# A change to a kernel

A Trainium2 kernel in Tile. Each change is traced through the code before it is run; then its result is given, and at the end why.

## The reference

~~~python
import jax, jax.numpy as jnp
from jax import lax
import numpy as np
D_MODEL = 1024
BATCH = 1
SEQ = 1024
DEPTH = 2
DEC_BATCH = 1
DEC_SEQ = 256
PAST_LEN = 128
GRID_W = 64
N_MEM = 256
D_MIX = 2 * D_MODEL
GROUP_W = D_MIX // 4
HEAD_DIM = 64
N_HEADS = GROUP_W // HEAD_DIM
N_KV_HEADS = 2
Q_PER_KV = N_HEADS // N_KV_HEADS
ROPE_PAIRS = HEAD_DIM // 4
ROPE_THETA = 10000.0
Q_BLOCK = 128
N_FOURIER_GROUPS = 4
FOURIER_W = GROUP_W // N_FOURIER_GROUPS
N_SGU_HEADS = 4
SGU_W = GROUP_W // N_SGU_HEADS
CHUNK = 128
N_MEM_HEADS = 4
MEM_HEAD_DIM = GROUP_W // N_MEM_HEADS
EPS = 1e-6
SPLIT_SIZES = (GROUP_W, N_KV_HEADS * HEAD_DIM, N_KV_HEADS * HEAD_DIM, GROUP_W,
               GROUP_W, GROUP_W, GROUP_W, GROUP_W, GROUP_W, GROUP_W, GROUP_W)
IN_W = sum(SPLIT_SIZES)
SPLIT_POINTS = tuple(int(v) for v in np.cumsum(SPLIT_SIZES)[:-1])
kernel_name = "hybrid_parallel_group_encoder"
def rms_norm(x, g):
    xf = x.astype(jnp.float32)
    y = xf * lax.rsqrt(jnp.mean(xf * xf, axis=-1, keepdims=True) + EPS)
    return (y * g.astype(jnp.float32)).astype(x.dtype)
def axial_rope_tables(S):
    rows = S // GRID_W
    row = jnp.broadcast_to(jnp.arange(rows, dtype=jnp.float32)[:, None], (rows, GRID_W)).reshape(S)
    col = jnp.broadcast_to(jnp.arange(GRID_W, dtype=jnp.float32)[None, :], (rows, GRID_W)).reshape(S)
    inv = ROPE_THETA ** (-jnp.arange(ROPE_PAIRS, dtype=jnp.float32) / ROPE_PAIRS)
    ang = jnp.stack([row[:, None] * inv, col[:, None] * inv], axis=1)
    return jnp.cos(ang), jnp.sin(ang)
def apply_axial_rope(x, cos, sin):
    B, S, H, _ = x.shape
    xr = x.astype(jnp.float32).reshape(B, S, H, 2, 2, ROPE_PAIRS)
    x1, x2 = xr[..., 0, :], xr[..., 1, :]
    c = cos[None, :, None]
    s = sin[None, :, None]
    out = jnp.stack([x1 * c - x2 * s, x2 * c + x1 * s], axis=-2)
    return out.reshape(B, S, H, HEAD_DIM).astype(x.dtype)
def self_attention(q, k, v):
    B, S = q.shape[0], q.shape[1]
    nblk = S // Q_BLOCK
    scale = HEAD_DIM ** -0.5
    qb = q.reshape(B, nblk, Q_BLOCK, N_KV_HEADS, Q_PER_KV, HEAD_DIM).transpose(1, 0, 2, 3, 4, 5)
    def one_block(qblk):
        s = jnp.einsum('bqkgd,bskd->bkgqs', qblk, k, preferred_element_type=jnp.float32) * scale
        p = jax.nn.softmax(s, axis=-1)
        return jnp.einsum('bkgqs,bskd->bqkgd', p.astype(v.dtype), v)
    o = lax.map(one_block, qb)
    return o.transpose(1, 0, 2, 3, 4, 5).reshape(B, S, N_HEADS * HEAD_DIM)
def fourier_mix(a, w_f):
    B, S, _ = a.shape
    ag = a.astype(jnp.float32).reshape(B, S, N_FOURIER_GROUPS, FOURIER_W)
    f = jnp.fft.fft2(ag, axes=(1, 3), norm='ortho').real
    y = jnp.einsum('bsgc,gcd->bsgd', f, w_f.astype(jnp.float32))
    return y.reshape(B, S, GROUP_W).astype(a.dtype)
def spatial_gating(u, vv, v_g, w_s, b_s):
    B, S, _ = u.shape
    vh = rms_norm(vv.reshape(B, S, N_SGU_HEADS, SGU_W), v_g)
    vc = vh.reshape(B, S // CHUNK, CHUNK, N_SGU_HEADS, SGU_W)
    sp = jnp.einsum('hpq,bnqhc->bnphc', w_s, vc) + b_s.T[None, None, :, :, None]
    return u * sp.reshape(B, S, GROUP_W)
def memory_attention(cq, mem, mem_g, w_mem_kv):
    B, S, _ = cq.shape
    kv = rms_norm(mem, mem_g) @ w_mem_kv
    mk, mv = jnp.split(kv, 2, axis=-1)
    M = mem.shape[1]
    mk = mk.reshape(B, M, N_MEM_HEADS, MEM_HEAD_DIM)
    mv = mv.reshape(B, M, N_MEM_HEADS, MEM_HEAD_DIM)
    qh = cq.reshape(B, S, N_MEM_HEADS, MEM_HEAD_DIM)
    s = jnp.einsum('bshd,bmhd->bhsm', qh, mk, preferred_element_type=jnp.float32) * (MEM_HEAD_DIM ** -0.5)
    p = jax.nn.softmax(s, axis=-1)
    o = jnp.einsum('bhsm,bmhd->bshd', p.astype(mv.dtype), mv)
    return o.reshape(B, S, GROUP_W)
def hybrid_layer(x, mem, cos, sin, pre_g, w_in, q_g, k_g, w_f, v_g, w_s, b_s, mem_g, w_mem_kv, w_out, post_g):
    B, S, _ = x.shape
    h = rms_norm(x, pre_g)
    z = h @ w_in
    (aq, ak, av, ag, fa, fg, su, sv, sg, mq, mg) = jnp.split(z, SPLIT_POINTS, axis=-1)
    q = rms_norm(aq.reshape(B, S, N_HEADS, HEAD_DIM), q_g)
    k = rms_norm(ak.reshape(B, S, N_KV_HEADS, HEAD_DIM), k_g)
    v = av.reshape(B, S, N_KV_HEADS, HEAD_DIM)
    q = apply_axial_rope(q, cos, sin)
    k = apply_axial_rope(k, cos, sin)
    o_att = self_attention(q, k, v) * jax.nn.silu(ag)
    o_four = fourier_mix(fa, w_f) * jax.nn.silu(fg)
    o_sgu = spatial_gating(su, sv, v_g, w_s, b_s) * jax.nn.silu(sg)
    o_mem = memory_attention(mq, mem, mem_g, w_mem_kv) * jax.nn.silu(mg)
    o = jnp.concatenate([o_att, o_four, o_sgu, o_mem], axis=-1) @ w_out
    return x + rms_norm(o, post_g)
def trunk(x, mem, pre_norm_g, w_in, q_norm_g, k_norm_g, w_fourier, sgu_norm_g, w_spatial,
          b_spatial, mem_norm_g, w_mem_kv, w_out, post_norm_g):
    cos, sin = axial_rope_tables(x.shape[1])
    for l in range(DEPTH):
        x = hybrid_layer(x, mem, cos, sin, pre_norm_g[l], w_in[l], q_norm_g[l], k_norm_g[l],
                         w_fourier[l], sgu_norm_g[l], w_spatial[l], b_spatial[l],
                         mem_norm_g[l], w_mem_kv[l], w_out[l], post_norm_g[l])
    return x
def setup_inputs(seed: int = 0) -> dict:
    key = jax.random.key(seed)
    ks = jax.random.split(key, 17)
    f32 = jnp.float32
    nrm = lambda k, shp, s: jax.random.normal(k, shp, f32) * s
    gain = lambda k, shp: 1.0 + 0.02 * jax.random.normal(k, shp, f32)
    return {
        "x_prompt": nrm(ks[0], (BATCH, SEQ, D_MODEL), 1.0),
        "x_sample": nrm(ks[1], (DEC_BATCH, DEC_SEQ, D_MODEL), 1.0),
        "mem_prompt": nrm(ks[2], (BATCH, N_MEM, D_MODEL), 1.0),
        "mem_sample": nrm(ks[3], (DEC_BATCH, N_MEM, D_MODEL), 1.0),
        "pre_norm_g": gain(ks[4], (DEPTH, D_MODEL)),
        "w_in": nrm(ks[5], (DEPTH, D_MODEL, IN_W), D_MODEL ** -0.5),
        "q_norm_g": gain(ks[6], (DEPTH, HEAD_DIM)),
        "k_norm_g": gain(ks[7], (DEPTH, HEAD_DIM)),
        "w_fourier": nrm(ks[8], (DEPTH, N_FOURIER_GROUPS, FOURIER_W, FOURIER_W), FOURIER_W ** -0.5),
        "sgu_norm_g": gain(ks[9], (DEPTH, N_SGU_HEADS, SGU_W)),
        "w_spatial": nrm(ks[10], (DEPTH, N_SGU_HEADS, CHUNK, CHUNK), CHUNK ** -0.5),
        "b_spatial": nrm(ks[11], (DEPTH, N_SGU_HEADS, CHUNK), 0.02),
        "mem_norm_g": gain(ks[12], (DEPTH, D_MODEL)),
        "w_mem_kv": nrm(ks[13], (DEPTH, D_MODEL, 2 * GROUP_W), D_MODEL ** -0.5),
        "w_out": nrm(ks[14], (DEPTH, D_MIX, D_MODEL), D_MIX ** -0.5),
        "post_norm_g": gain(ks[15], (DEPTH, D_MODEL)),
    }
def reference(x_prompt, x_sample, mem_prompt, mem_sample, pre_norm_g, w_in, q_norm_g, k_norm_g,
              w_fourier, sgu_norm_g, w_spatial, b_spatial, mem_norm_g, w_mem_kv, w_out, post_norm_g):
    y_prompt = trunk(x_prompt, mem_prompt, pre_norm_g, w_in, q_norm_g, k_norm_g, w_fourier,
                     sgu_norm_g, w_spatial, b_spatial, mem_norm_g, w_mem_kv, w_out, post_norm_g)
    y_sample = trunk(x_sample, mem_sample, pre_norm_g, w_in, q_norm_g, k_norm_g, w_fourier,
                     sgu_norm_g, w_spatial, b_spatial, mem_norm_g, w_mem_kv, w_out, post_norm_g)
    return (y_prompt, y_sample)
_drawn_inputs = setup_inputs
def setup_inputs(seed=0):
    import zlib
    import numpy as np
    out = dict(_drawn_inputs(seed))
    spreads = {}
    factors = {'q_norm_g': 8.0,
     'k_norm_g': 8.0,
     'sgu_norm_g': 3.386,
     'b_spatial': 3.215,
     'mem_norm_g': 8.0}
    for name, (base, spread) in spreads.items():
        noise = np.random.default_rng([zlib.crc32(name.encode()), seed]).standard_normal(out[name].shape)
        drawn = base * np.exp(spread * noise) if base else spread * noise
        out[name] = __import__('jax').numpy.asarray(drawn.astype(out[name].dtype))
    for name, factor in factors.items():
        out[name] = (out[name] * factor).astype(out[name].dtype)
    return out
~~~

## The kernel

This version passes the check below. Parts that the changes do not touch are left out, as marked.

~~~python
from contextlib import ExitStack
import numpy as np
import concourse.bass as bass
import concourse.tile as tile
from concourse import mybir
from concourse._compat import with_exitstack
F32 = mybir.dt.float32
F32R = mybir.dt.float32r
AF = mybir.ActivationFunctionType
ALU = mybir.AluOpType
AX = mybir.AxisListType
P = 128
DEPTH = 2
D = 1024
KC = D // P
SEQ = 1024
DEC = 256
NMEM = 256
NT = (SEQ + DEC) // P
HD = 64
EPS = 1e-6
GROUPS = ((0, 512), (512, 512), (1024, 256))
N_C4, N_C2 = 20, 8
SLAB_SV = (0, 3)
SLAB_SGU = (1, 2, 4, 5)
SLAB_FOUR = (6, 7, 8, 9)
SLAB_MEM = (10, 11, 12, 13)
SLAB_KV, SLAB_Q = 14, (15, 16)
SLAB_AG = (17, 18)
N_SLAB = 19
def group_of(t):
    g = t // 4
    return g, t - 4 * g
class Stream:
    def __init__(self):
        self.now = 0.0
        self.pending = []
        self.n = 0
    def later(self, delay, fn):
        self.n += 1
        self.pending.append((self.now + delay, self.n, fn))
        self.pending.sort(key=lambda e: e[:2])
    def tick(self, cost):
        self.now += cost
        while self.pending and self.pending[0][0] <= self.now:
            self.pending.pop(0)[2]()
    def drain(self):
        while self.pending:
            self.now = max(self.now, self.pending[0][0])
            self.pending.pop(0)[2]()
    def until(self, done):
        while not done():
            self.now = max(self.now, self.pending[0][0])
            self.pending.pop(0)[2]()
# ... lines 55 to 65 left out
):
    nc = tc.nc
    sb = ctx.enter_context(tc.tile_pool(name="sb", bufs=1))
    ps = ctx.enter_context(tc.tile_pool(name="ps", bufs=1, space=bass.MemoryType.PSUM))
    nid = [0]
    def uid(s):
        nid[0] += 1
        return f"{s}{nid[0]}"
    def a16(shape, dt=F32R):
        return sb.tile(shape, dt, tag="a16", bufs=4, name=uid("a16_"))
    def a8(shape, dt=F32R):
        return sb.tile(shape, dt, tag="a8", bufs=2, name=uid("a8_"))
    def c4(shape, dt=F32):
        return sb.tile(shape, dt, tag="c4", bufs=N_C4, name=uid("c4_"))
    def c2(shape, dt=F32):
        return sb.tile(shape, dt, tag="c2", bufs=N_C2, name=uid("c2_"))
    def wr(shape):
        return sb.tile(shape, F32, tag="wr", bufs=3, name=uid("wr_"))
    def ws(shape):
        return sb.tile(shape, F32R, tag="ws", bufs=2, name=uid("ws_"))
    def st(shape, tag="st", bufs=16):
        return sb.tile(shape, F32, tag=tag, bufs=bufs, name=uid("st_"))
    def mm(shape):
        return ps.tile(shape, F32, tag="mm", bufs=4, name=uid("mm_"))
    def s2(shape):
        return ps.tile(shape, F32, tag="s2", bufs=2, name=uid("s2_"))
    def fv(t):
        return t.bitcast(F32)
    S = Stream()
    PASSES = ((0, 0), (0, 1), (1, 0))
    T512, T256, TT = 0.216, 0.109, 0.109
    ident = sb.tile([P, P], F32, name="ident")
    nc.sync.dma_start(ident, c_ident)
    mhalf = sb.tile([P, 8], F32, name="mhalf")
    nc.vector.memset(mhalf, -0.5)
    def dram(name, shape):
        return tc.dram_tile(shape, F32, name=name)
    def bcast(src, n):
        return src.unsqueeze(0).to_broadcast([P, n])
    def split(hi, lo, src):
        nc.scalar.copy(hi, src)
        nc.vector.tensor_tensor(lo, src, fv(hi), ALU.subtract)
    def rstd_of(ss, n, count):
        m = st([P, n])
        nc.gpsimd.tensor_scalar(m, ss, 1.0 / count, EPS, ALU.mult, ALU.add)
        r = st([P, n])
        nc.gpsimd.tensor_tensor(r, m, mhalf[:, :n], ALU.pow)
        return r
    def load_split(src, shape):
        w = ws([P, 2] + shape)
        half = shape[0] // 2
        for i in range(2):
            s = slice(i * half, (i + 1) * half)
            raw = wr([P, half] + shape[1:])
            nc.sync.dma_start(raw, src[:, s])
            split(w[:, 0, s], w[:, 1, s], raw)
        return w
    slabs = []
    for l in range(DEPTH):
        if l == 0:
            slabs += [(("mem", m, i), w_mem_kv[m, i], [KC, 256]) for m in range(DEPTH) for i in range(4)]
        slabs += [(("in", l, i), w_in[l, i], [KC, 256]) for i in range(N_SLAB)]
        slabs += [(("out", l, q, h), w_out[l, q, h], [4, 512]) for q in (2, 1, 3, 0) for h in range(2)]
    held = {}
    nxt = [0]
    def prefetch():
        if nxt[0] < len(slabs):
            key, src, shape = slabs[nxt[0]]
            held[key] = load_split(src, shape)
            nxt[0] += 1
    def slab(*key):
        if key not in held:
            prefetch()
        w = held.pop(key)
        prefetch()
        return w
    def norm_rows(x_sb, gb):
        xs = c4([P, D])
        ss = st([P, 1])
        nc.scalar.activation(xs, x_sb, AF.Square, accum_out=ss)
        r = rstd_of(ss, 1, D)
        nc.vector.scalar_tensor_tensor(xs, x_sb, r, gb, ALU.mult, ALU.mult)
        return xs
    def transpose_rows(xs):
        pt = s2([P, KC, P])
        for k in range(KC):
            nc.tensor.transpose(pt[:, k, :], xs[:, k * P:(k + 1) * P], ident)
        return pt
    class HT:
        def __init__(self):
            self.t = []
            for g, (t0, n) in enumerate(GROUPS):
                alloc = a16 if n == 512 else a8
                self.t.append((alloc([P, KC, n]), alloc([P, KC, n])))
            self.ready = set()
        def put(self, t, xs):
            g, tt = group_of(t)
            hi, lo = self.t[g]
            s = slice(tt * P, (tt + 1) * P)
            pt = transpose_rows(xs)
            nc.scalar.copy(hi[:, :, s], pt)
            nc.vector.tensor_tensor(lo[:, :, s], pt, fv(hi)[:, :, s], ALU.subtract)
            self.ready.add(t)
            S.tick(8 * TT)
        def need(self, t0, t1):
            S.until(lambda: all(t in self.ready for t in range(t0, t1)))
    def proj_cols(w, c, hT, g):
        t0, n = GROUPS[g]
        hT.need(t0 // P, (t0 + n) // P)
        acc = mm([P, 512])
        i = 0
        for k in range(KC):
            for a, b in PASSES:
                nc.tensor.matmul(
                    acc[:, :n], w[:, a, k, c * P:(c + 1) * P], hT.t[g][b][:, k, :],
                    start=i == 0, stop=i == 3 * KC - 1)
                i += 1
        return acc
    def proj_rows(w, t, hT):
        g, tt = group_of(t)
        hT.need(t, t + 1)
        acc = mm([P, 512])
# ... lines 188 to 195 left out
    def cols_cost(g):
        return 24 * (T512 if g < 2 else T256)
    ROWS_COST = 24 * T256
    def gate(acc_ap, out_ap, n):
        nc.scalar.activation(out_ap, acc_ap, AF.Tanh, scale=0.5)
        nc.vector.scalar_tensor_tensor(out_ap, out_ap, 1.0, acc_ap, ALU.add, ALU.mult)
    mk_d = [dram(f"mk{l}", [P, 4, 512]) for l in range(DEPTH)]
    mv_d = [dram(f"mv{l}", [P, 4, 512]) for l in range(DEPTH)]
    def memory_kv(l):
        gb = c4([P, D])
        nc.sync.dma_start(gb, bcast(mem_g[l], D))
        mT = [[c4([P, 2, 512], F32R) for _ in range(4)] for _ in range(2)]
        done = set()
        def put(mt, xs):
            pt = transpose_rows(xs)
            s = slice(mt * P, (mt + 1) * P)
            for k in range(4):
                split(mT[0][k][:, :, s], mT[1][k][:, :, s], pt[:, 2 * k:2 * k + 2, :])
            done.add(mt)
            S.tick(8 * TT)
        for mt in range(4):
            src = mem_prompt if mt < 2 else mem_sample
            x_sb = c4([P, D])
            nc.sync.dma_start(x_sb, src[(mt % 2) * P:(mt % 2 + 1) * P, :])
            xs = norm_rows(x_sb, gb)
            S.later(0 if l == 0 else 6, lambda mt=mt, xs=xs: put(mt, xs))
        yield
        for i in range(2):
            w = slab("mem", l, i)
            S.until(lambda: len(done) == 4)
            for c in range(2):
                acc = mm([P, 512])
                j = 0
                for k in range(KC):
                    for a, b in PASSES:
                        nc.tensor.matmul(acc, w[:, a, k, c * P:(c + 1) * P], mT[b][k // 2][:, k % 2, :],
                                         start=j == 0, stop=j == 3 * KC - 1)
                        j += 1
                o = c2([P, 512])
                nc.scalar.activation(o, acc, AF.Copy, scale=float(P) ** -0.5)
                nc.sync.dma_start(mk_d[l][:, 2 * i + c, :], o)
                S.tick(24 * T512)
                yield
        for i in range(2):
            w = slab("mem", l, 2 + i)
            for mt in range(4):
                acc = mm([P, 512])
                j = 0
                for k in range(KC):
                    for a, b in PASSES:
                        nc.tensor.matmul(acc[:, :256], mT[a][k // 2][:, k % 2, mt * P:(mt + 1) * P], w[:, b, k, :],
                                         start=j == 0, stop=j == 3 * KC - 1)
                        j += 1
                o = c2([P, 256])
                nc.vector.tensor_copy(o, acc[:, :256])
                nc.sync.dma_start(mv_d[l][:, mt, i * 256:(i + 1) * 256], o)
                S.tick(24 * T256)
                yield
    def sgu_pair(l, hT, i, o_d, wsT, bsp, vg):
        w = slab("in", l, SLAB_SV[i])
        vn = []
        for g, (t0, n) in enumerate(GROUPS):
            nt = n // P
            raw = (c4 if g < 2 else c2)([P, nt, 2, P])
            ss = st([P, nt * 2])
            for tt in range(nt):
                acc = proj_rows(w, t0 // P + tt, hT)
                sq = c2([P, 2, P])
                for h in range(2):
                    nc.scalar.activation(sq[:, h, :], acc[:, h * P:(h + 1) * P], AF.Square,
                                         accum_out=ss[:, tt * 2 + h:tt * 2 + h + 1])
                nc.vector.tensor_copy(raw[:, tt].rearrange("p h c -> p (h c)"), acc[:, :256])
                S.tick(ROWS_COST)
            r = rstd_of(ss, nt * 2, P)
            rv = raw.rearrange("p t h c -> p (t h) c")
            nc.vector.tensor_tensor(rv, rv, r.unsqueeze(2).to_broadcast([P, nt * 2, P]), ALU.mult)
            vn.append(raw)
        for h in range(2):
            hh = 2 * i + h
            w = slab("in", l, SLAB_SGU[hh])
            for g, (t0, n) in enumerate(GROUPS):
                nt = n // P
                su = proj_cols(w, 0, hT, g)
                S.tick(cols_cost(g))
                sp = s2([P, 512])
                for tt in range(nt):
                    nc.tensor.matmul(sp[:, tt * P:(tt + 1) * P], vn[g][:, tt, h, :], wsT[:, hh, :],
                                     start=True, stop=True)
                o = c2([P, 512])
                nc.vector.scalar_tensor_tensor(
                    o[:, :n].rearrange("p (t q) -> p t q", q=P),
                    sp[:, :n].rearrange("p (t q) -> p t q", q=P), vg[:, hh:hh + 1],
                    bsp[:, hh, :].unsqueeze(1).to_broadcast([P, nt, P]), ALU.mult, ALU.add)
                nc.vector.tensor_tensor(o[:, :n], o[:, :n], su[:, :n], ALU.mult)
                sg = proj_cols(w, 1, hT, g)
                gt = c2([P, 512])
                gate(sg[:, :n], gt[:, :n], n)
                nc.vector.tensor_tensor(o[:, :n], o[:, :n], gt[:, :n], ALU.mult)
                nc.sync.dma_start(o_d[8 + hh][:, t0:t0 + n], o[:, :n])
                S.tick(cols_cost(g))
    def fourier_setup(l):
        cs = c2([P, 2, P])
        nc.sync.dma_start(cs, c_dft)
        wf = c2([P, 4, P])
        nc.sync.dma_start(wf, w_fourier[l])
        pos = []
        for k1 in range(4):
            raw = wr([P, 2, 2, 256])
            nc.sync.dma_start(raw, c_pos[k1])
            m = [c4([P, 2, 2, 256], F32R) for _ in range(2)]
            split(m[0], m[1], raw)
            pos.append(m)
        cw = [c4([P, 4, 2, P], F32R) for _ in range(2)]
        for q in range(2):
            acc = s2([P, 4, P])
            nc.tensor.matmul(acc.rearrange("p g d -> p (g d)"), cs[:, q, :],
                             wf.rearrange("p g d -> p (g d)"), start=True, stop=True)
            split(cw[0][:, :, q, :], cw[1][:, :, q, :], acc)
        return cw, pos
    def fourier_group(l, hT, h, o_d, cw, pos):
        c = 4 + h
        w = slab("in", l, SLAB_FOUR[h])
        def chan(acc, hi, lo):
            for j, (s, b) in enumerate(((hi, 0), (hi, 1), (lo, 0))):
                nc.tensor.matmul(acc, s, cw[b][:, h].rearrange("p q d -> p (q d)"), start=j == 0, stop=j == 2)
# ... lines 321 to 387 left out
        def pos_even():
            op = s2([P, 4, 256])
            env["op"] = op
            for e in range(2):
                position(op[:, 2 * e, :], [x[:, e] for x in env["even"]], 2 * e)
            S.tick(24 * T256)
# ... lines 394 to 409 left out
        def gate_block(g):
            acc = proj_cols(w, 1, hT, g)
            t0, n = GROUPS[g]
            gate(acc[:, :n], gp[:, t0:t0 + n] if g < 2 else gs, n)
            S.tick(cols_cost(g))
# ... lines 415 to 423 left out
    def memory_setup(l):
        out = []
        for src in (mk_d[l], mv_d[l]):
            hl = []
            for c in range(2):
                raw = wr([P, 2, 512])
                nc.sync.dma_start(raw, src[:, 2 * c:2 * c + 2])
                t = [c4([P, 2, 512], F32R) for _ in range(2)]
                split(t[0], t[1], raw)
                hl.append(t)
            out.append(hl)
        return out
    def memory_head(l, hT, h, o_d, mk, mv):
        w = slab("in", l, SLAB_MEM[h])
        for g in range(3):
            memory_unit(w, hT, h, g, o_d, mk, mv)
    def memory_unit(w, hT, h, g, o_d, mk, mv):
        t0, n = GROUPS[g]
        nt = n // P
        m0 = 0 if g < 2 else 256
        acc = proj_cols(w, 0, hT, g)
# ... lines 445 to 481 left out
        def values(hl):
            acc = mm([P, 512])
            j = 0
            for mt in range(2):
                mi = mt if g < 2 else 2 + mt
                for a, b in PASSES:
                    nc.tensor.matmul(acc[:, :n], mv[mi // 2][a][:, mi % 2, h * P:(h + 1) * P], hl[b][:, mt, :],
                                     start=j == 0, stop=j == 5)
                    j += 1
            o = c2([P, 512])
            nc.vector.tensor_tensor(o[:, :n], acc[:, :n], gt[:, :n], ALU.mult)
            nc.sync.dma_start(o_d[12 + h][:, t0:t0 + n], o[:, :n])
            S.tick(6 * (T512 if g < 2 else T256))
        S.later(0, scores)
    def attention_gates(l, hT):
        ag = [dram(f"ag{l}_{t}", [P, 4, P]) for t in range(NT)]
        for i in range(2):
            w = slab("in", l, SLAB_AG[i])
            for g, (t0, n) in enumerate(GROUPS):
                for h in range(2):
                    acc = proj_cols(w, h, hT, g)
                    o = c2([P, 512])
                    gate(acc[:, :n], o[:, :n], n)
                    for tt in range(n // P):
                        nc.sync.dma_start(ag[t0 // P + tt][:, 2 * i + h, :], o[:, tt * P:(tt + 1) * P])
                    S.tick(cols_cost(g))
        return ag
    def rope_tables(l, g_src, gs_src, scale):
        raw = wr([P, 2, 8, HD])
        nc.sync.dma_start(raw, c_rope)
        gb = st([P, 2, HD], tag="ropeg", bufs=1)
        nc.sync.dma_start(gb[:, 0], bcast(g_src[l], HD))
        nc.sync.dma_start(gb[:, 1], bcast(gs_src[l], HD))
        tab = c4([P, 2, 8, HD])
        for u in range(2):
            nc.vector.scalar_tensor_tensor(
                tab[:, u], raw[:, u], scale,
                gb[:, u].unsqueeze(1).to_broadcast([P, 8, HD]), ALU.mult, ALU.mult)
        return tab
# ... lines 521 to 525 left out
        ss = st([P, nh])
        nc.vector.tensor_reduce(ss, sq, axis=AX.X, op=ALU.add)
# ... lines 528 to 543 left out
        kT = []
# ... lines 545 to 550 left out
        v8 = c4([P, 8, P])
        v2 = c2([P, 2, P])
# ... lines 553 to 571 left out
        q_d = [dram(f"q{l}_{t}", [P, 8, HD]) for t in range(NT)]
# ... lines 573 to 580 left out
    def attention(l, q_d, kT, v8, v2, ag, o_d):
        def prep_q(t):
            q = c2([P, 8, HD])
            nc.sync.dma_start(q, q_d[t])
            qhl = c4([P, 8, 2, HD], F32R)
            split(qhl[:, :, 0, :], qhl[:, :, 1, :], q)
            return qhl
        def turn_q(qhl):
            qT = c4([P, 8, P], F32R)
            for kv in range(2):
                pt = mm([P, 4, P])
                for j in range(4):
                    nc.tensor.transpose(pt[:, j, :], fv(qhl)[:, 4 * kv + j].rearrange("p a d -> p (a d)"), ident)
                if kv == 0:
                    nc.scalar.copy(qT[:, 0:4], pt)
                else:
                    nc.vector.tensor_copy(qT[:, 4:8], pt)
            return qT
        tiles = {}
        def open_tile(t):
            g, _ = group_of(t)
            nk = SEQ if g < 2 else DEC
            gt = c2([P, 4, P])
            nc.sync.dma_start(gt, ag[t])
            alloc = a16 if g < 2 else c4
            tiles[t] = dict(
                nk=nk, gt=gt, rs=st([P, 4, 2], tag="rowsum", bufs=3),
                pt=[alloc([P, nk // P, 4, P], F32) for _ in range(2)])
        def score(t, h):
            g, _ = group_of(t)
            e = tiles[t]
            nk = e["nk"]
            kv, j = h // 4, h % 4
            s = s2([P, 1024])
            for kg in ((0, 1) if g < 2 else (2,)):
                n = GROUPS[kg][1]
                c0 = GROUPS[kg][0] if g < 2 else 0
                for b in range(2):
                    nc.tensor.matmul(s[:, c0:c0 + n], e["qT"][:, h, :], kT[kg][b][:, kv, :],
                                     start=b == 0, stop=b == 1)
            nm = st([P, 1])
            nc.vector.tensor_reduce(nm, s[:, :nk], axis=AX.X, op=ALU.max, negate=True)
            p = c4([P, 1024])
            nc.scalar.activation(p[:, :nk], s[:, :nk], AF.Exp, bias=nm, accum_out=e["rs"][:, j, kv:kv + 1])
            e[h] = p
# ... lines 626 to 651 left out
        def values(t, kt):
# ... lines 653 to 662 left out
            if kt == nkt - 1:
                o = c2([P, 4, P])
                nc.vector.tensor_tensor(o, acc, e["gt"], ALU.mult)
                for j in range(4):
                    nc.sync.dma_start(o_d[j][:, t * P:(t + 1) * P], o[:, j, :])
                del tiles[t]
        qhl = prep_q(0)
        open_tile(0)
        tiles[0]["qT"] = turn_q(qhl)
        score(0, 0)
        work = [(t, h) for t in range(NT) for h in range(8)]
        todo = []
        for i, (t, h) in enumerate(work):
            if h == 2 and t + 1 < NT:
                qhl = prep_q(t + 1)
            if h == 5 and t + 1 < NT:
                open_tile(t + 1)
                tiles[t + 1]["qT"] = turn_q(qhl)
            if i + 1 < len(work):
                score(*work[i + 1])
            if todo:
                todo.pop(0)()
            turn(t, h)
            if h == 7:
                for f in todo:
                    f()
                todo = [lambda t=t: norm_gate(t)]
                nkt = tiles[t]["nk"] // P
                todo += [lambda t=t, kt=kt: values(t, kt) for kt in range(nkt)]
                if nkt == 8:
                    a, b = todo[0], todo[1]
                    todo[0:2] = [lambda a=a, b=b: (a(), b())]
        for f in todo:
            f()
        S.tick(170)
    def rows_of(arr, t):
        return arr[0][t * P:(t + 1) * P, :] if t < 8 else arr[1][(t - 8) * P:(t - 7) * P, :]
    def output(l, o_d, x_src, x_dst, next_g):
        y = [c4([P, D]) for _ in range(NT)]
        gb = gn = hT = None
        for qi, qt in enumerate((2, 1, 3, 0)):
            oT = []
            for g, (t0, n) in enumerate(GROUPS):
                o = (a16 if n == 512 else a8)([P, 2, 4, n])
                for c in range(0, 4, 2):
                    raw = wr([P, 2, n])
                    for cc in range(2):
                        nc.sync.dma_start(raw[:, cc, :], o_d[4 * qt + c + cc][:, t0:t0 + n])
                    nc.scalar.activation(o[:, 0, c:c + 2], raw, AF.Copy, scale=0.5)
                    nc.vector.scalar_tensor_tensor(o[:, 1, c:c + 2], raw, 0.5, fv(o)[:, 0, c:c + 2],
                                                   ALU.mult, ALU.subtract)
                oT.append(o)
            if qi == 3:
                gb = c4([P, D])
                nc.sync.dma_start(gb, bcast(post_g[l], D))
                if next_g is not None:
                    gn = c4([P, D])
                    nc.sync.dma_start(gn, bcast(next_g, D))
            for hf in range(2):
                w = slab("out", l, qt, hf)
                if qi == 3 and hf == 1 and next_g is not None:
                    hT = HT()
                for t in range(NT):
                    g, tt = group_of(t)
                    acc = mm([P, 512])
                    j = 0
                    for c in range(4):
                        for a, b in PASSES:
                            nc.tensor.matmul(acc, oT[g][:, a, c, tt * P:(tt + 1) * P], w[:, b, c, :],
                                             start=j == 0, stop=j == 11)
                            j += 1
                    ys = y[t][:, hf * 512:(hf + 1) * 512]
                    if qi == 0:
                        nc.scalar.copy(ys, acc)
                    else:
                        nc.vector.tensor_tensor(ys, ys, acc, ALU.add)
                    S.tick(12 * T512)
                    if qi < 3 or hf == 0:
                        continue
                    xr = c4([P, D])
                    nc.sync.dma_start(xr, x_src[t])
                    xn = norm_rows(y[t], gb)
                    nc.vector.tensor_tensor(xn, xn, xr, ALU.add)
                    nc.sync.dma_start(x_dst[t], xn)
                    if next_g is not None:
                        xs = norm_rows(xn, gn)
                        S.later(10, lambda t=t, xs=xs: hT.put(t, xs))
        return hT
    xin = [rows_of((x_prompt, x_sample), t) for t in range(NT)]
    xout = [rows_of((y_prompt, y_sample), t) for t in range(NT)]
    xmid = [dram(f"xmid{t}", [P, D]) for t in range(NT)]
    first = memory_kv(0)
    next(first)
    hT = HT()
    gb = None
    for t in range(NT):
        next(first, None)
        if gb is None:
            gb = c4([P, D])
            nc.sync.dma_start(gb, bcast(pre_g[0], D))
        x_sb = c4([P, D])
        nc.sync.dma_start(x_sb, xin[t])
        xs = norm_rows(x_sb, gb)
        S.later(6, lambda t=t, xs=xs: hT.put(t, xs))
    for _ in first:
        pass
    for _ in memory_kv(1):
        pass
    for l in range(DEPTH):
        o_d = [dram(f"o{l}_{c}", [P, SEQ + DEC]) for c in range(16)]
        cst = c4([P, 2, 4, P])
        nc.sync.dma_start(cst[:, 0], w_spatial[l])
        nc.sync.dma_start(cst[:, 1].rearrange("p h q -> p (h q)"), bcast(b_spatial[l], 512))
        vg = st([P, 4], tag="vg", bufs=1)
        nc.sync.dma_start(vg, v_g[l])
        for i in range(2):
            sgu_pair(l, hT, i, o_d, cst[:, 0], cst[:, 1], vg)
        cw, pos = fourier_setup(l)
        for h in range(4):
            fourier_group(l, hT, h, o_d, cw, pos)
        mk, mv = memory_setup(l)
        for h in range(4):
            memory_head(l, hT, h, o_d, mk, mv)
        q_d, kT, v8, v2 = attention_qkv(l, hT)
        ag = attention_gates(l, hT)
        S.drain()
        attention(l, q_d, kT, v8, v2, ag, o_d)
        last = l == DEPTH - 1
        hT = output(l, o_d, xin if l == 0 else xmid, xout if last else xmid, None if last else pre_g[l + 1])
def _constants():
    ident = np.eye(P, dtype=np.float32)
    t = np.arange(SEQ)
    row = (t // 64).astype(np.float32)
    col = (t % 64).astype(np.float32)
    inv = np.float32(10000.0) ** (-np.arange(16, dtype=np.float32) / np.float32(16))
    ang = np.stack([row[:, None] * inv, col[:, None] * inv], axis=1).astype(np.float32)
    cos = np.cos(ang.astype(np.float64))
    sin = np.sin(ang.astype(np.float64))
    ct = np.stack([cos, cos], axis=2).reshape(SEQ, HD)
    sn = np.stack([-sin, sin], axis=2).reshape(SEQ, HD)
    rope = np.stack([ct, sn]).reshape(2, 8, P, HD).transpose(2, 0, 1, 3).astype(np.float32)
    m = np.arange(P)
    a = 2 * np.pi * (np.outer(m, m) % P) / P
    dft = np.stack([np.cos(a), np.sin(a)], axis=1).astype(np.float64) / np.sqrt(P)
    n2 = np.arange(256)
    pos = np.zeros((4, 256, 2, 256))
    for k1 in range(4):
        a = 2 * np.pi * (np.outer(n2, 4 * n2 + k1) % 1024) / 1024
        pos[k1, :, 0] = np.cos(a) / 32
        pos[k1, :, 1] = -np.sin(a) / 32
    pos = pos.reshape(4, 2, P, 2, 256).transpose(0, 2, 1, 3, 4)
    return {"c_ident": ident, "c_rope": rope, "c_dft": dft.astype(np.float32), "c_pos": pos.astype(np.float32)}
def _layout(inputs):
# ... lines 816 to 820 left out
    half = np.arange(128)
# ... lines 822 to 832 left out
    w_in = f["w_in"][:, :, cols.reshape(-1)].reshape(DEPTH, KC, P, N_SLAB, 256).transpose(0, 3, 2, 1, 4)
    rows = np.arange(2048)
    for j in range(4):
        d = np.arange(64)
        rows[128 * j:128 * j + 128] = np.concatenate([64 * j + d, 64 * (j + 4) + d])
    w_out = f["w_out"][:, rows, :].reshape(DEPTH, 4, 4, P, 2, 512).transpose(0, 1, 4, 3, 2, 5)
    w_mem = f["w_mem_kv"].reshape(DEPTH, KC, P, 4, 256).transpose(0, 3, 2, 1, 4)
    sw = np.arange(HD).reshape(2, 2, 16)[:, ::-1].reshape(HD)
    out = {
        "x_prompt": f["x_prompt"][0], "x_sample": f["x_sample"][0],
        "mem_prompt": f["mem_prompt"][0], "mem_sample": f["mem_sample"][0],
        "pre_g": f["pre_norm_g"], "mem_g": f["mem_norm_g"], "post_g": f["post_norm_g"],
        "w_in": w_in, "w_mem_kv": w_mem, "w_out": w_out,
        "q_g": f["q_norm_g"], "q_gs": f["q_norm_g"][:, sw], "k_g": f["k_norm_g"], "k_gs": f["k_norm_g"][:, sw],
        "w_fourier": f["w_fourier"].transpose(0, 2, 1, 3),
        "v_g": f["sgu_norm_g"].transpose(0, 2, 1),
        "w_spatial": f["w_spatial"].transpose(0, 3, 1, 2),
        "b_spatial": f["b_spatial"].reshape(DEPTH, 512),
    }
    out.update(_constants())
    return {k: np.ascontiguousarray(v) for k, v in out.items()}
_OUTS = [((SEQ, D), "float32"), ((DEC, D), "float32")]
def kernel(**inputs):
    import concourse.bacc as _bacc
    from concourse.bass_utils import run_bass_kernel_spmd as _run
    nc = _bacc.Bacc("TRN2", target_bir_lowering=False, num_devices=1, dynamic_dma_scratch_size=1024)
    arrays, args = {}, []
    for name, a in _layout(inputs).items():
        arrays[f"in_{name}_dram"] = a
        args.append(nc.dram_tensor(f"in_{name}_dram", a.shape, mybir.dt.from_np(a.dtype), kind="ExternalInput").ap())
    for i, (shape, dtype) in enumerate(_OUTS):
        dt = mybir.dt.from_np(np.dtype(dtype))
        args.append(nc.dram_tensor(f"out_{i}_dram", shape, dt, kind="ExternalOutput").ap())
    with tile.TileContext(nc) as tc:
        trunk_kernel(tc, *args)
    r = _run(nc, [arrays], core_ids=[0])
    return tuple(r.results[0][f"out_{i}_dram"][None] for i in range(2))
~~~

## The check

Each version is built for the chip and then run in the instruction-level simulator with its race detector on. The run must end, and the outputs must be finite and agree with the reference within bounds. A version can fail by a data race, a semaphore race, a deadlock, NaN or inf, wrong values, a read of memory that it has not written, or a refusal by the build. The simulator fills memory that was never written with NaN and refuses most reads of bytes that still belong to an earlier tile. Tile gives a tile its slot at its first write; tiles of one tag take their slots in the order in which the code first writes them, while other ready work may be reordered; a deadlock over slots is found when the kernel is built.

## Change 1, to the kernel above

~~~diff
--- before.py
+++ after.py
@@ -111,27 +111,37 @@
         r = st([P, n])
         nc.gpsimd.tensor_tensor(r, m, mhalf[:, :n], ALU.pow)
         return r
-    def load_split(src, shape):
+    def load_split(src, shape, gain=None):
         w = ws([P, 2] + shape)
         half = shape[0] // 2
         for i in range(2):
             s = slice(i * half, (i + 1) * half)
             raw = wr([P, half] + shape[1:])
             nc.sync.dma_start(raw, src[:, s])
-            split(w[:, 0, s], w[:, 1, s], raw)
+            if gain is None:
+                split(w[:, 0, s], w[:, 1, s], raw)
+                continue
+            for k in range(half):
+                kk = i * half + k
+                g = gain[:, kk:kk + 1]
+                nc.scalar.activation(w[:, 0, kk], raw[:, k], AF.Copy, scale=g)
+                nc.vector.scalar_tensor_tensor(w[:, 1, kk], raw[:, k], g, fv(w)[:, 0, kk], ALU.mult, ALU.subtract)
         return w
     slabs = []
     for l in range(DEPTH):
+        g = sb.tile([P, KC], F32, name=f"pre_g{l}")
+        nc.sync.dma_start(g, pre_g[l])
+        slabs += [(("in", l, i), w_in[l, i], [KC, 256], g) for i in range(6)]
         if l == 0:
             slabs += [(("mem", m, i), w_mem_kv[m, i], [KC, 256]) for m in range(DEPTH) for i in range(4)]
-        slabs += [(("in", l, i), w_in[l, i], [KC, 256]) for i in range(N_SLAB)]
+        slabs += [(("in", l, i), w_in[l, i], [KC, 256], g) for i in range(6, N_SLAB)]
         slabs += [(("out", l, q, h), w_out[l, q, h], [4, 512]) for q in (2, 1, 3, 0) for h in range(2)]
     held = {}
     nxt = [0]
     def prefetch():
         if nxt[0] < len(slabs):
-            key, src, shape = slabs[nxt[0]]
-            held[key] = load_split(src, shape)
+            key, *args = slabs[nxt[0]]
+            held[key] = load_split(*args)
             nxt[0] += 1
     def slab(*key):
         if key not in held:
@@ -139,11 +149,16 @@
         w = held.pop(key)
         prefetch()
         return w
-    def norm_rows(x_sb, gb):
+    def norm_begin(x_sb):
         xs = c4([P, D])
         ss = st([P, 1])
         nc.scalar.activation(xs, x_sb, AF.Square, accum_out=ss)
-        r = rstd_of(ss, 1, D)
+        return xs, rstd_of(ss, 1, D)
+    def norm_rows(x_sb, gb=None):
+        xs, r = norm_begin(x_sb)
+        if gb is None:
+            nc.vector.tensor_scalar(xs, x_sb, r, None, ALU.mult)
+            return xs
         nc.vector.scalar_tensor_tensor(xs, x_sb, r, gb, ALU.mult, ALU.mult)
         return xs
     def transpose_rows(xs):
@@ -201,7 +216,7 @@
         nc.vector.scalar_tensor_tensor(out_ap, out_ap, 1.0, acc_ap, ALU.add, ALU.mult)
     mk_d = [dram(f"mk{l}", [P, 4, 512]) for l in range(DEPTH)]
     mv_d = [dram(f"mv{l}", [P, 4, 512]) for l in range(DEPTH)]
-    def memory_kv(l):
+    def memory_prep(l, delay):
         gb = c4([P, D])
         nc.sync.dma_start(gb, bcast(mem_g[l], D))
         mT = [[c4([P, 2, 512], F32R) for _ in range(4)] for _ in range(2)]
@@ -218,8 +233,9 @@
             x_sb = c4([P, D])
             nc.sync.dma_start(x_sb, src[(mt % 2) * P:(mt % 2 + 1) * P, :])
             xs = norm_rows(x_sb, gb)
-            S.later(0 if l == 0 else 6, lambda mt=mt, xs=xs: put(mt, xs))
-        yield
+            S.later(delay * (mt + 1), lambda mt=mt, xs=xs: put(mt, xs))
+        return mT, done
+    def memory_kv(l, mT, done, between):
         for i in range(2):
             w = slab("mem", l, i)
             S.until(lambda: len(done) == 4)
@@ -235,9 +251,10 @@
                 nc.scalar.activation(o, acc, AF.Copy, scale=float(P) ** -0.5)
                 nc.sync.dma_start(mk_d[l][:, 2 * i + c, :], o)
                 S.tick(24 * T512)
-                yield
         for i in range(2):
             w = slab("mem", l, 2 + i)
+            if i == 1:
+                between()
             for mt in range(4):
                 acc = mm([P, 512])
                 j = 0
@@ -250,8 +267,7 @@
                 nc.vector.tensor_copy(o, acc[:, :256])
                 nc.sync.dma_start(mv_d[l][:, mt, i * 256:(i + 1) * 256], o)
                 S.tick(24 * T256)
-                yield
-    def sgu_pair(l, hT, i, o_d, wsT, bsp, vg):
+    def sgu_pair(l, hT, i, o_d, wsT, bsp, vg, between=lambda: None):
         w = slab("in", l, SLAB_SV[i])
         vn = []
         for g, (t0, n) in enumerate(GROUPS):
@@ -273,6 +289,8 @@
         for h in range(2):
             hh = 2 * i + h
             w = slab("in", l, SLAB_SGU[hh])
+            if h == 1:
+                between()
             for g, (t0, n) in enumerate(GROUPS):
                 nt = n // P
                 su = proj_cols(w, 0, hT, g)
@@ -493,8 +511,7 @@
             nc.sync.dma_start(o_d[12 + h][:, t0:t0 + n], o[:, :n])
             S.tick(6 * (T512 if g < 2 else T256))
         S.later(0, scores)
-    def attention_gates(l, hT):
-        ag = [dram(f"ag{l}_{t}", [P, 4, P]) for t in range(NT)]
+    def attention_gates(l, hT, ag):
         for i in range(2):
             w = slab("in", l, SLAB_AG[i])
             for g, (t0, n) in enumerate(GROUPS):
@@ -505,7 +522,7 @@
                     for tt in range(n // P):
                         nc.sync.dma_start(ag[t0 // P + tt][:, 2 * i + h, :], o[:, tt * P:(tt + 1) * P])
                     S.tick(cols_cost(g))
-        return ag
+                    yield
     def rope_tables(l, g_src, gs_src, scale):
         raw = wr([P, 2, 8, HD])
         nc.sync.dma_start(raw, c_rope)
@@ -603,7 +620,7 @@
             gt = c2([P, 4, P])
             nc.sync.dma_start(gt, ag[t])
             alloc = a16 if g < 2 else c4
-            tiles[t] = dict(
+            tiles[t].update(
                 nk=nk, gt=gt, rs=st([P, 4, 2], tag="rowsum", bufs=3),
                 pt=[alloc([P, nk // P, 4, P], F32) for _ in range(2)])
         def score(t, h):
@@ -667,17 +684,19 @@
                     nc.sync.dma_start(o_d[j][:, t * P:(t + 1) * P], o[:, j, :])
                 del tiles[t]
         qhl = prep_q(0)
+        yield
+        tiles[0] = dict(qT=turn_q(qhl))
         open_tile(0)
-        tiles[0]["qT"] = turn_q(qhl)
         score(0, 0)
+        yield
         work = [(t, h) for t in range(NT) for h in range(8)]
         todo = []
         for i, (t, h) in enumerate(work):
             if h == 2 and t + 1 < NT:
                 qhl = prep_q(t + 1)
             if h == 5 and t + 1 < NT:
+                tiles[t + 1] = dict(qT=turn_q(qhl))
                 open_tile(t + 1)
-                tiles[t + 1]["qT"] = turn_q(qhl)
             if i + 1 < len(work):
                 score(*work[i + 1])
             if todo:
@@ -692,82 +711,114 @@
                 if nkt == 8:
                     a, b = todo[0], todo[1]
                     todo[0:2] = [lambda a=a, b=b: (a(), b())]
+            yield
         for f in todo:
             f()
-        S.tick(170)
+            yield
     def rows_of(arr, t):
         return arr[0][t * P:(t + 1) * P, :] if t < 8 else arr[1][(t - 8) * P:(t - 7) * P, :]
-    def output(l, o_d, x_src, x_dst, next_g):
-        y = [c4([P, D]) for _ in range(NT)]
-        gb = gn = hT = None
-        for qi, qt in enumerate((2, 1, 3, 0)):
+    def output(l, o_d, x_src, x_dst, next_hT):
+        last = l == DEPTH - 1
+        y = {}
+        gb = None
+        def load_o(qt, pieces=False):
             oT = []
             for g, (t0, n) in enumerate(GROUPS):
-                o = (a16 if n == 512 else a8)([P, 2, 4, n])
+                whole = None
+                if g == 0 or not pieces:
+                    whole = (a16 if n == 512 else a8)([P, 4, 2, n])
+                parts = []
                 for c in range(0, 4, 2):
                     raw = wr([P, 2, n])
                     for cc in range(2):
                         nc.sync.dma_start(raw[:, cc, :], o_d[4 * qt + c + cc][:, t0:t0 + n])
-                    nc.scalar.activation(o[:, 0, c:c + 2], raw, AF.Copy, scale=0.5)
-                    nc.vector.scalar_tensor_tensor(o[:, 1, c:c + 2], raw, 0.5, fv(o)[:, 0, c:c + 2],
-                                                   ALU.mult, ALU.subtract)
-                oT.append(o)
-            if qi == 3:
-                gb = c4([P, D])
-                nc.sync.dma_start(gb, bcast(post_g[l], D))
-                if next_g is not None:
-                    gn = c4([P, D])
-                    nc.sync.dma_start(gn, bcast(next_g, D))
+                    for cc in range(2):
+                        o = whole[:, c + cc] if whole is not None else (c4 if n == 512 else c2)([P, 2, n], F32R)
+                        nc.scalar.activation(o[:, 0], raw[:, cc], AF.Copy, scale=0.5)
+                        nc.vector.scalar_tensor_tensor(o[:, 1], raw[:, cc], 0.5, fv(o)[:, 0],
+                                                       ALU.mult, ALU.subtract)
+                        parts.append(o)
+                oT.append(parts)
+            return oT
+        def product(oT, w, t, hf, first):
+            g, tt = group_of(t)
+            acc = mm([P, 512])
+            j = 0
+            for c in range(4):
+                for a, b in PASSES:
+                    nc.tensor.matmul(acc, oT[g][c][:, a, tt * P:(tt + 1) * P], w[:, b, c, :],
+                                     start=j == 0, stop=j == 11)
+                    j += 1
+            if t not in y:
+                y[t] = c4([P, D])
+            ys = y[t][:, hf * 512:(hf + 1) * 512]
+            if first:
+                nc.scalar.copy(ys, acc)
+            else:
+                nc.vector.tensor_tensor(ys, ys, acc, ALU.add)
+            S.tick(12 * T512)
+        sums = {}
+        halves = [slice(hf * 512, (hf + 1) * 512) for hf in range(2)]
+        def half_done(t, hf):
+            yh = y[t][:, halves[hf]]
+            if hf == 0:
+                sums[t] = st([P, 2], tag="ysum", bufs=6)
+            ss = sums[t]
+            nc.scalar.activation(c2([P, 512]), yh, AF.Square, accum_out=ss[:, hf:hf + 1])
+            if hf == 1:
+                s1 = st([P, 1])
+                nc.gpsimd.tensor_tensor(s1, ss[:, 0:1], ss[:, 1:2], ALU.add)
+                r = rstd_of(s1, 1, D)
+            nc.gpsimd.tensor_tensor(yh, yh, gb[:, halves[hf]], ALU.mult)
+            if hf == 1:
+                xr = c4([P, D])
+                nc.sync.dma_start(xr, x_src[t])
+                S.later(5, lambda: residual(t, xr, r))
+        def residual(t, xr, r):
+            for s in halves:
+                nc.vector.scalar_tensor_tensor(xr[:, s], y[t][:, s], r, xr[:, s], ALU.mult, ALU.add)
+                nc.sync.dma_start(x_dst[t][:, s], xr[:, s])
+            if last:
+                return
+            xs, r2 = norm_begin(xr)
+            S.later(4, lambda: scale(t, xs, xr, r2))
+        def scale(t, xs, xr, r2):
+            nc.scalar.activation(xs, xr, AF.Copy, scale=r2)
+            S.later(3, lambda: hT[0].put(t, xs))
+        hT = next_hT
+        for qt in (2, 1, 3):
+            oT = load_o(qt)
             for hf in range(2):
                 w = slab("out", l, qt, hf)
-                if qi == 3 and hf == 1 and next_g is not None:
-                    hT = HT()
                 for t in range(NT):
-                    g, tt = group_of(t)
-                    acc = mm([P, 512])
-                    j = 0
-                    for c in range(4):
-                        for a, b in PASSES:
-                            nc.tensor.matmul(acc, oT[g][:, a, c, tt * P:(tt + 1) * P], w[:, b, c, :],
-                                             start=j == 0, stop=j == 11)
-                            j += 1
-                    ys = y[t][:, hf * 512:(hf + 1) * 512]
-                    if qi == 0:
-                        nc.scalar.copy(ys, acc)
-                    else:
-                        nc.vector.tensor_tensor(ys, ys, acc, ALU.add)
-                    S.tick(12 * T512)
-                    if qi < 3 or hf == 0:
-                        continue
-                    xr = c4([P, D])
-                    nc.sync.dma_start(xr, x_src[t])
-                    xn = norm_rows(y[t], gb)
-                    nc.vector.tensor_tensor(xn, xn, xr, ALU.add)
-                    nc.sync.dma_start(x_dst[t], xn)
-                    if next_g is not None:
-                        xs = norm_rows(xn, gn)
-                        S.later(10, lambda t=t, xs=xs: hT.put(t, xs))
-        return hT
+                    product(oT, w, t, hf, qt == 2)
+                    yield
+        oT = load_o(0, True)
+        gb = c4([P, D])
+        nc.sync.dma_start(gb, bcast(post_g[l], D))
+        w = [slab("out", l, 0, hf) for hf in range(2)]
+        if not last:
+            hT.append(HT())
+        lead = 3
+        for i in range(NT + lead):
+            if i < NT:
+                product(oT, w[0], i, 0, False)
+                half_done(i, 0)
+            if i >= lead:
+                product(oT, w[1], i - lead, 1, False)
+                half_done(i - lead, 1)
+            yield
     xin = [rows_of((x_prompt, x_sample), t) for t in range(NT)]
     xout = [rows_of((y_prompt, y_sample), t) for t in range(NT)]
     xmid = [dram(f"xmid{t}", [P, D]) for t in range(NT)]
-    first = memory_kv(0)
-    next(first)
     hT = HT()
-    gb = None
     for t in range(NT):
-        next(first, None)
-        if gb is None:
-            gb = c4([P, D])
-            nc.sync.dma_start(gb, bcast(pre_g[0], D))
         x_sb = c4([P, D])
         nc.sync.dma_start(x_sb, xin[t])
-        xs = norm_rows(x_sb, gb)
-        S.later(6, lambda t=t, xs=xs: hT.put(t, xs))
-    for _ in first:
-        pass
-    for _ in memory_kv(1):
-        pass
+        if t == 0:
+            prefetch()
+        xs = norm_rows(x_sb)
+        S.later(0, lambda t=t, xs=xs: hT.put(t, xs))
     for l in range(DEPTH):
         o_d = [dram(f"o{l}_{c}", [P, SEQ + DEC]) for c in range(16)]
         cst = c4([P, 2, 4, P])
@@ -775,20 +826,41 @@
         nc.sync.dma_start(cst[:, 1].rearrange("p h q -> p (h q)"), bcast(b_spatial[l], 512))
         vg = st([P, 4], tag="vg", bufs=1)
         nc.sync.dma_start(vg, v_g[l])
-        for i in range(2):
-            sgu_pair(l, hT, i, o_d, cst[:, 0], cst[:, 1], vg)
-        cw, pos = fourier_setup(l)
+        sgu_pair(l, hT, 0, o_d, cst[:, 0], cst[:, 1], vg)
+        four = []
+        early = lambda: four.extend(fourier_setup(l))
+        prep = []
+        if l == 0:
+            sgu_pair(l, hT, 1, o_d, cst[:, 0], cst[:, 1], vg, lambda: prep.extend(memory_prep(0, 6)))
+            m1 = memory_prep(1, 9)
+            memory_kv(0, *prep, lambda: None)
+            memory_kv(1, *m1, early)
+        else:
+            sgu_pair(l, hT, 1, o_d, cst[:, 0], cst[:, 1], vg, early)
+        cw, pos = four
         for h in range(4):
             fourier_group(l, hT, h, o_d, cw, pos)
         mk, mv = memory_setup(l)
         for h in range(4):
             memory_head(l, hT, h, o_d, mk, mv)
         q_d, kT, v8, v2 = attention_qkv(l, hT)
-        ag = attention_gates(l, hT)
-        S.drain()
-        attention(l, q_d, kT, v8, v2, ag, o_d)
+        ag = [dram(f"ag{l}_{t}", [P, 4, P]) for t in range(NT)]
+        att = attention(l, q_d, kT, v8, v2, ag, o_d)
+        for i, _ in enumerate(attention_gates(l, hT, ag)):
+            if i == 5:
+                S.drain()
+            if i >= 8:
+                next(att)
         last = l == DEPTH - 1
-        hT = output(l, o_d, xin if l == 0 else xmid, xout if last else xmid, None if last else pre_g[l + 1])
+        out_hT = []
+        out = output(l, o_d, xin if l == 0 else xmid, xout if last else xmid, out_hT)
+        with tc.manual_schedule(engines={mybir.EngineType.PE}):
+            for i, _ in enumerate(att):
+                if i >= 61 and i % 2 == 1:
+                    next(out)
+        for _ in out:
+            pass
+        hT = out_hT[0] if out_hT else None
 def _constants():
     ident = np.eye(P, dtype=np.float32)
     t = np.arange(SEQ)
@@ -841,7 +913,7 @@
     out = {
         "x_prompt": f["x_prompt"][0], "x_sample": f["x_sample"][0],
         "mem_prompt": f["mem_prompt"][0], "mem_sample": f["mem_sample"][0],
-        "pre_g": f["pre_norm_g"], "mem_g": f["mem_norm_g"], "post_g": f["post_norm_g"],
+        "pre_g": f["pre_norm_g"].reshape(DEPTH, KC, P).transpose(0, 2, 1), "mem_g": f["mem_norm_g"], "post_g": f["post_norm_g"],
         "w_in": w_in, "w_mem_kv": w_mem, "w_out": w_out,
         "q_g": f["q_norm_g"], "q_gs": f["q_norm_g"][:, sw], "k_g": f["k_norm_g"], "k_gs": f["k_norm_g"][:, sw],
         "w_fourier": f["w_fourier"].transpose(0, 2, 1, 3),
@@ -863,7 +935,7 @@
     for i, (shape, dtype) in enumerate(_OUTS):
         dt = mybir.dt.from_np(np.dtype(dtype))
         args.append(nc.dram_tensor(f"out_{i}_dram", shape, dt, kind="ExternalOutput").ap())
-    with tile.TileContext(nc) as tc:
+    with tile.TileContext(nc, schedule_with_timeline_sim=True) as tc:
         trunk_kernel(tc, *args)
     r = _run(nc, [arrays], core_ids=[0])
     return tuple(r.results[0][f"out_{i}_dram"][None] for i in range(2))
~~~

### Trace

1. The diff, in order.
   - `load_split` takes `gain`. It writes `w[:, 0, kk]` and `w[:, 1, kk]` per k chunk (tags ws, wr).
   - Two tiles `pre_g{l}` [P, 8] are added. The slab list puts "in" slabs 0 to 5 before the "mem" slabs.
   - `norm_rows` splits into `norm_begin` plus an optional gain.
   - `memory_kv` splits into `memory_prep` (8 c4 `mT`, later delays `delay * (mt + 1)`) and `memory_kv` with `between`. `sgu_pair` gains `between`.
   - `attention_gates` and `attention` become generators. `turn_q` now runs before `open_tile`, and `S.tick(170)` is gone.
   - `output` becomes a generator with lazy `y`, `load_o` pieces in c4/c2, a `ysum` tag, and the callbacks `residual` and `scale`.
   - The main loop is re-ordered, with `manual_schedule` on PE. `pre_g` gets a [DEPTH, P, KC] layout, and the timeline simulation is switched on.

2. Gain. Is `gain[:, kk]` the gain of the rows in `w[:, :, kk]`? `w_in` is laid out as row kk*P + p, and `pre_g` reshaped (DEPTH, KC, P) and transposed (0, 2, 1) gives g[p, kk] = pre_g[kk*128+p]. They agree. The ACT copy takes a [P,1] scale, and `scalar_tensor_tensor` computes raw*g - hi. Both are legal. hT now carries x*r without gain in both layers: layer 0 through `norm_rows(x_sb)`, layer 1 through `scale=r2`. All "in" slabs have the gain; "mem" slabs keep `gb`.

3. Slab order. With l=0 the uses are in 0, 1, 2, then 3, 4, 5, then mem 0 to 7, then in 6 onward. `SLAB_SV = (0, 3)` and `SLAB_SGU = (1, 2, 4, 5)` match. The last part takes out(0, hf=0) and out(0, hf=1) together. Each `slab` call prefetches one more, so taking hf=1 prefetches the next layer's in 0, which is a third ws tile with two slots. Its first write waits for the release of hf=0, whose readers are products `w[0]`, t up to 9. Do those need that tile? No; they need only `w[0]` and `oT`. The wr raws behind it are not needed by later output code, which loads no more wr. Closed.

4. c4 slots (20) in the memory part. After pair 1, mT0 holds 8. `memory_prep(1, 9)` leaves 4 xs, with gb and x_sb done. The first put at 9 writes 8 mT1: 8+8+4 = 20, which fits. `early` in `memory_kv(1)` meets mT1 8 + pos 8 + cw 2 = 18. At `between` of pair 1 in layer 0: cst 1, vn 2, gb 1, xs 4, x_sb 1, then mT 8, at most 17.

5. Are the gates written before attention reads them? The gates yield 12 times. At i=5 `S.drain()` runs. i=6 and 7 finish group 0 of slab 1. At i=8 `prep_q(0)` runs, and at i=9, after group 1, `open_tile(0)` reads `ag[0]`. Groups 0 and 1 are complete there, and hT's four a16 tiles have had their last use. Tiles 8 and 9 read `ag` much later. `next(att)` runs 4 times, through work items 0 and 1.

6. Interleaving with output. `enumerate(att)` index i is work item i+2, so i=61 is item 63, t=7, h=7. The first `next(out)` runs `load_o(2)`, which needs two a16. Tile 6's values were popped during tile 7's eight items, so only tile 7's two `pt` tiles are held: 2+2 = 4. The `o_d` chunks read are 8 to 11, written by the SGU long before. Next are chunks 4 to 7 and 12 to 15, also earlier parts. `load_o(0, True)` reads the attention chunks; is attention finished? `next(out)` runs at i=61, 63, ..., 79, 10 products of qt=2 only, so `load_o(0, True)` comes in the trailing `for _ in out` loop. Closed.

7. c4 there: kT's four tiles of groups 0 and 1 end with score(7,7) at item 62, and v8 ends with the last values of tile 7 at item 71. At item 71 five y exist; with v8, pt, qT, qhl and p about a dozen are live. At item 79 nine y and tile 9's pt stay below 20 as far as the printed lines show. Parts of `turn` and `values` are left out.

8. Last part of output. c4: y 10 + four pieces of group 1 + gb = 15. a16: one whole for group 0 plus HT's g0 pair is 3. HT's g1 lo is first written at put(4), after product(w[1], 3), the last reader of the whole. In the steady state xr 2 and xs 2 with 8 y give 17. It fits.

9. SBUF: a16 65536, a8 16384, c4 81920, c2 16384, wr 12288, ws 32768 = 225280 bytes. Small tiles before are about 1.7 KB; new are pre_g 2*32 and ysum 6*32 = 256. The total is near 227.2 KB of bytes against 229376 - 1024 = 228352 with the 1024-byte scratch. It fits for the printed tiles.

10. Who writes `x_dst`? Before, `nc.sync.dma_start(x_dst[t], xn)` stood directly in the loop. Now only `residual` writes it, by `nc.sync.dma_start(x_dst[t][:, s], xr[:, s])`, and `residual` is queued by `S.later(5, lambda: residual(t, xr, r))`. Does each queued callback run? `S` runs callbacks only in `tick`, `drain` and `until`.
    - First trip: i=3, t=0, queued at time T. At i=4 two products tick 2*2.592 = 5.184 >= 5, so residual(0) runs.
    - Middle: i=6, t=3, the same through i=7.
    - Last: i=9 queues t=6. From i=10 `if i < NT` is false, so each trip has one product, 2.592. i=10 queues t=7, and i=11 and 12 give 5.184, so residual(7) runs inside i=12. i=11 queues t=8, and i=12 adds only 2.592 < 5. i=12 queues t=9 after its product, and nothing ticks afterwards.
    Thus residual(8) and residual(9) are pending when the generator ends.

11. Who runs them next? In layer 0 the pending callbacks are served by layer 1: the ticks in `sgu_pair` pop residual, scale and put in turn. In layer 1, `for _ in out: pass` is followed by `hT = out_hT[0] if out_hT else None`, and the loop over `DEPTH` ends. The function ends at `def _constants():`. The only `S.drain()` is at i == 5 of the gates, before output. No `put` ticks in the last layer either, since `if last: return` stops the chain. So the two callbacks never emit instructions.

12. What is missing? `xout[8]` and `xout[9]` come from `rows_of((y_prompt, y_sample), t)`: rows 0 to 127 and 128 to 255 of y_sample, the entire second output. No other line writes it. The products, squares and gain multiplies on y[8] and y[9] are emitted but lead nowhere; this creates no wait and no illegal operand. The memory of that output is never written, so it holds the simulator's NaN fill.

13. Remaining places. GpSimd multiplies `yh` by `gb` in SBUF, legal. The Square of `yh` reads before that in-place write, ordered by Tile. The `lambda: residual(t, xr, r)` closes over locals of its own `half_done` call, so no late binding. The default tag of the `pre_g{l}` tiles is builder behaviour; with the name as tag they are separate.

14. Weighing. The missing residuals are certain on every schedule. A slot deadlock under the manual PE order is only possible, and the counts above fit. The forecast is that the build and run end and y_sample comes back as NaN.

Verdict before the run: it produces NaN or inf (chance of passing: 4 in 100).

### Result

The version produced NaN or inf.

~~~text
output 0 (1, 1024, 1024): relative error 4.641e-06 (under 2e-2 is asked for); farthest at (0, 129, 518): 1.8372091054916382 for 1.8370931148529053
output 1 (1, 256, 1024): relative error nan (under 2e-2 is asked for); farthest at (0, 0, 0): nan for -1.9701716899871826; 262144 of 262144 elements are not finite
~~~

## Trying a fix

Steps 10 to 12 found this fault. The 262144 non-finite elements of output 1 are all 256 * 1024 of `y_sample`, tiles 8 and 9. A repair must run the callbacks still queued after the last layer; one drain behind the layer loop leaves layer 0's overlap unchanged.

~~~diff
--- before.py
+++ after.py
@@ -862,4 +862,5 @@
             pass
         hT = out_hT[0] if out_hT else None
+    S.drain()
 def _constants():
     ident = np.eye(P, dtype=np.float32)
~~~

The drain runs `residual` for tiles 8 and 9 of layer 1, and `last` ends each chain there, so `y_sample` gets all its stores. The callbacks allocate no tile: `y[t]`, `xr` and `r` already exist, and nothing follows them that needs a slot. Output 0 already agreed at 4.641e-06 and had crossed layer 0's queue. The remaining risk is a wrong value or race in the tail that the NaN hid, which looks small. Chance of passing: 95 in 100.

The patched version passed the check.

The run confirms that the added `S.drain()` cures the fault: both outputs are now finite and within bounds; the patched version was not run on a chip. The drain stands behind the layer loop, so it gives up no part of the change, and layer 0's leftovers are still popped by layer 1. A drain under `if last:` at the end of `output` would be another place; it was not run.

## Why change 1 failed

The rule comes from the code. A callback queued by `S.later` emits its instructions only when `tick`, `drain` or `until` pops it. Before the change the store to `x_dst` was emitted directly in the loop and needed no pop. A chip would be harmed too: the failing program holds no store to `y_sample`, so the buffer keeps whatever it held (not run).

The trace in hindsight. Steps 10, 11 and 12 decided it and hold: the tick arithmetic of the last trips, the absence of a later drain, and the link from two tiles to the whole second output. Step 7 rested partly on left-out lines of `turn` and `values`, and step 13 left the default tag of the `pre_g{l}` tiles to builder behaviour. The run to the end and the good first output settle the doubts about slots, space, slab order and gain folding for the build and simulator. The patched version passes, so the check shows no second fault behind this one.

To carry over. When a change moves an output store into a host-side deferred queue, count the ticks after the last entries are queued, and check that something empties the queue after the final layer, not only between layers.
